# A change to a kernel

A Trainium2 kernel in raw Bass. Each change is traced through the code before it is run; then its result is given, and at the end why.

## The inputs

From the reference program:

~~~python
D_MODEL = 1024
BATCH = 1
SEQ = 1024
DEPTH = 2
N_POOL_LAYERS = DEPTH // 2
N_ATTN_LAYERS = DEPTH - N_POOL_LAYERS
POOL_WINDOWS = (2, 4, 8, 16)
N_POOL_GROUPS = len(POOL_WINDOWS)
POOL_GROUP_WIDTH = D_MODEL // N_POOL_GROUPS
HEAD_DIM = 64
N_HEADS = D_MODEL // HEAD_DIM
Q_BLOCK = 128
ATTN_SCALE = HEAD_DIM ** -0.5
NEG_BIG = -1e30
N_GROUPS = 4
EXPERTS_PER_GROUP = 4
N_EXPERTS = N_GROUPS * EXPERTS_PER_GROUP
TOP_K = 2
D_EXPERT = D_MODEL // 4
EPS = 1e-6
kernel_name = "yoco_pool_fox_hmoe_trunk"
_drawn_inputs = setup_inputs
def setup_inputs(seed: int = 0) -> dict:
    key = jax.random.key(seed)
    ks = jax.random.split(key, 21)
    f32 = jnp.float32
    D = D_MODEL
    HD_ALL = N_HEADS * HEAD_DIM
    GW = POOL_GROUP_WIDTH
    def nrm(k, shape, fan_in):
        return jax.random.normal(k, shape, f32) * fan_in ** -0.5
    def gain(k, shape):
        return 1.0 + 0.02 * jax.random.normal(k, shape, f32)
    return {
        "x": jax.random.normal(ks[0], (BATCH, SEQ, D), f32),
        "mix_norm": gain(ks[1], (DEPTH, D)),
        "ffn_norm": gain(ks[2], (DEPTH, D)),
        "pool_w": nrm(ks[3], (N_POOL_LAYERS, N_POOL_GROUPS, GW, GW), GW),
        "pool_scale": 0.5 + 0.05 * jax.random.normal(ks[4], (N_POOL_LAYERS, D), f32),
        "kv_norm": gain(ks[5], (D,)),
        "w_k": nrm(ks[6], (D, HD_ALL), D),
        "w_v": nrm(ks[7], (D, HD_ALL), D),
        "w_f": nrm(ks[8], (D, N_HEADS), D),
        "b_f": 2.0 + 0.5 * jax.random.normal(ks[9], (N_HEADS,), f32),
        "w_q": nrm(ks[10], (N_ATTN_LAYERS, D, HD_ALL), D),
        "w_o": nrm(ks[11], (N_ATTN_LAYERS, HD_ALL, D), HD_ALL),
        "router_g": nrm(ks[12], (DEPTH, D, N_GROUPS), D),
        "router_g_b": 0.01 * jax.random.normal(ks[13], (DEPTH, N_GROUPS), f32),
        "router_e": nrm(ks[14], (DEPTH, D, N_EXPERTS), D),
        "router_e_b": 0.01 * jax.random.normal(ks[15], (DEPTH, N_EXPERTS), f32),
        "w_gate": nrm(ks[16], (DEPTH, N_EXPERTS, D, D_EXPERT), D),
        "w_up": nrm(ks[17], (DEPTH, N_EXPERTS, D, D_EXPERT), D),
        "w_down": nrm(ks[18], (DEPTH, N_EXPERTS, D_EXPERT, D), D_EXPERT),
        "final_norm": gain(ks[19], (D,)),
    }
def setup_inputs(seed=0):
    import zlib
    import numpy as np
    out = dict(_drawn_inputs(seed))
    spreads = {}
    factors = {'kv_norm': 3.462, 'router_g_b': 4.47, 'router_e_b': 3.584, 'final_norm': 2.836}
    for name, (base, spread) in spreads.items():
        noise = np.random.default_rng([zlib.crc32(name.encode()), seed]).standard_normal(out[name].shape)
        drawn = base * np.exp(spread * noise) if base else spread * noise
        out[name] = __import__('jax').numpy.asarray(drawn.astype(out[name].dtype))
    for name, factor in factors.items():
        out[name] = (out[name] * factor).astype(out[name].dtype)
    return out
~~~

## The kernel

This version passes the check below. Parts that the changes do not touch are left out, as marked.

~~~python
import concourse.bass as bass
from concourse import mybir
F32 = mybir.dt.float32
F32R = mybir.dt.float32r
BF16 = mybir.dt.bfloat16
I32 = mybir.dt.int32
U32 = mybir.dt.uint32
ALU = mybir.AluOpType
ACT = mybir.ActivationFunctionType
AX = mybir.AxisListType
P = 128
S = 1024
D = 1024
T = S // P
K = D // P
HEADS, HD = 16, 64
# ... lines 17 to 19 left out
NE = G * E
FE = 256
KF = FE // P
TOPK = 2
BLOCKS = (TOPK * S + NE * (P - 1)) // P
# ... lines 25 to 28 left out
CH = 2048
# ... lines 30 to 32 left out
def trunk(nc, x, mix_norm, ffn_norm, pool_w, pool_scale, kv_norm, w_k, w_v, w_f, b_f, w_q, w_o,
          router_g, router_g_b, router_e, router_e_b, w_gate, w_up, w_down, final_norm, out):
    start = (nc.sbuf_base + 31) // 32 * 32
    REG = 32768
    R = [start, start + REG, start + 2 * REG]
    RAW0 = start + 3 * REG
    SPL0 = RAW0 + 6 * CH * 4
    SMALL0 = SPL0 + 6 * CH * 4
    small_at = [SMALL0]
    def at(name, shape, dtype, offset):
        return nc.alloc_sbuf_tensor_at(name, shape, dtype, offset=offset)
# ... lines 44 to 48 left out
    def small(name, shape, dtype=F32):
        t = at(name, shape, dtype, small_at[0])
        small_at[0] += size(shape, dtype)
        return t
# ... lines 53 to 60 left out
    w_hi = at("w_hi", [P, 3, CH], F32R, SPL0)
    w_lo = at("w_lo", [P, 3, CH], F32R, SPL0 + 3 * CH * 4)
    ident = small("ident", [P, P])
    ones = small("ones", [P, P])
    before = small("before", [P, P])
    upto = small("upto", [P, P])
# ... lines 67 to 69 left out
    stage = small("stage", [P, 4, 512], F32R)
    sumsq = small("sumsq", [P, T])
    inv = small("inv", [P, T])
    halfneg = small("halfneg", [P, T])
    gain_kv = small("gain_kv", [P, K])
    gain_q = small("gain_q", [P, K])
# ... lines 76 to 82 stand in the diff
    idx_now = small("idx_now", [P, 2], I32)
    idle = small("idle", [P, 1])
    limit = nc.sbuf_usable_end
    assert small_at[0] <= limit, small_at[0] - limit
    h0 = at("h0", [P, T, D], F32, R[0])
    h1 = at("h1", [P, T, D], F32, R[2])
    pool_x = at("pool_x", [P, T, D], F32, R[1])
    (band, band0, band_prev, dT_hi, dT_lo, gain_bc0, scale_bc, idx_row) = pack([
        ("band", [P, 4, P], F32), ("band0", [P, 4, P], F32), ("band_prev", [P, 4, P], F32),
# ... lines 92 to 97 stand in the diff
        m = {}
        def put(specs, offset, lim):
            for (name, shape, dtype), t in zip(specs, pack([(f"{n}_{L}", s, d) for n, s, d in specs], offset, lim)):
# ... lines 101 to 118 stand in the diff
    io4 = small("io4", [P, 4])
    thr = small("thr", [P, T])
    tokid = small("tokid", [P, T])
    assert small_at[0] <= limit, small_at[0] - limit
    hT_hi = at("hT_hi", [P, K, S], F32R, R[1])
    hT_lo = at("hT_lo", [P, K, S], F32R, R[2])
    (q1, q2, k1, k2) = pack([(n, [P, 2, S], F32R) for n in ("q1", "q2", "k1", "k2")], R[1], R[2])
    val = at("val", [P, T, D], F32, R[0])
    o_tok = at("o_tok", [P, T, D], F32, R[2])
    probs = at("probs", [P, 2, S], F32, RAW0 + 2 * CH * 4)
    probsT = at("probsT", [P, 2, S], F32, RAW0 + 3 * CH * 4)
# ... lines 130 to 136 stand in the diff
    ps = nc.alloc_psum_tensor("ps", [P, 8, 512], F32)
    def banks(a, n=1):
        return ps[:, a:a + n, :].rearrange("p b n -> p (b n)")
    xn_d = nc.dram_tensor("xn_d", [S, D], F32)
    y_d = nc.dram_tensor("y_d", [BLOCKS * P, D], F32)
    h_d = nc.dram_tensor("h_d", [S, D], F32)
# ... lines 143 to 146 left out
    def sem(name):
        return nc.alloc_semaphore(name=name)
    consts = sem("consts")
    x_in = [sem(f"x_in{t}") for t in range(T)]
    gains_in = sem("gains_in")
    loaded = [[sem(f"loaded{s}_{q}") for q in range(2)] for s in range(3)]
    hi_done = [sem(f"hi_done{s}") for s in range(3)]
    lo_done = [sem(f"lo_done{s}") for s in range(3)]
    used = [sem(f"used{s}") for s in range(3)]
# ... lines 156 to 158 left out
    sq_done = sem("sq_done")
    inv_done = sem("inv_done")
# ... lines 161 to 163 left out
    barrier = sem("barrier")
# ... lines 165 to 190 left out
    act_done = sem("act_done")
    aT_ps = sem("aT_ps")
    aT_hi_done = sem("aT_hi_done")
# ... lines 194 to 203 stand in the diff
    hT_lo_done = sem("hT_lo_done")
    wf_done = sem("wf_done")
# ... lines 206 to 212 stand in the diff
    ones_out = sem("ones_out")
    v_ps = sem("v_ps")
    v_done = sem("v_done")
# ... lines 216 to 237 left out
    PROJ = []
# ... lines 239 to 243 left out
    M_MOE1 = tuple(nxt)
# ... lines 245 to 249 left out
    def load(sp, s, m, par, parts, needed=None):
        sp_wait(sp, lo_done[s], m, -1)
        if needed is not None:
            sp.sem_inc(slot_free, 1)
# ... lines 254 to 266 left out
    def hi(act, s, m, par, gain=None):
        act.wait_ge(loaded[s][par], loaded_value(m, par))
        sp_wait(act, used[s], m, 0)
        src = raw[:, raw_slot(s, par), :]
        if gain is None:
            return act.activation(w_hi[:, s, :], src, ACT.Copy).then_inc(hi_done[s], 1)
        n = CH // K
        for k in range(K):
            ins = act.activation(w_hi[:, s, k * n:(k + 1) * n], src[:, k * n:(k + 1) * n], ACT.Copy,
                                 scale=gain[:, k:k + 1])
        ins.then_inc(hi_done[s], 1)
    def lo(dve, s, m, par, gain=None):
        dve.wait_ge(hi_done[s], m + 1)
        src = raw[:, raw_slot(s, par), :]
        if gain is None:
            return dve.tensor_tensor(w_lo[:, s, :], src, w_hi[:, s, :].bitcast(F32), ALU.subtract)\
                      .then_inc(lo_done[s], 1)
        n = CH // K
        for k in range(K):
            ins = dve.scalar_tensor_tensor(out=w_lo[:, s, k * n:(k + 1) * n], in0=src[:, k * n:(k + 1) * n],
                                           scalar=gain[:, k:k + 1],
                                           in1=w_hi[:, s, k * n:(k + 1) * n].bitcast(F32),
                                           op0=ALU.mult, op1=ALU.subtract)
        ins.then_inc(lo_done[s], 1)
    def three(pe, o, a_hi, a_lo, b_hi, b_lo, first, last):
        pe.matmul(o, a_hi, b_hi, start=first, stop=False)
        pe.matmul(o, a_hi, b_lo, start=False, stop=False)
        return pe.matmul(o, a_lo, b_hi, start=False, stop=last)
    n_barrier = {}
    def meet(eng, key):
        n_barrier[key] = n_barrier.get(key, 0) + 1
        eng.drain().then_inc(barrier, 1)
        eng.wait_ge(barrier, 4 * n_barrier[key])
# ... lines 300 to 322 left out
    def count(eng, *counts):
        eng.drain()
        for sems, n in counts:
            for sm in sems:
                eng.sem_inc(sm, n)
# ... lines 328 to 335 left out
    def bc(ap, shape):
        return ap.to_broadcast(shape)
    block = nc.Block()
    block.__enter__()
    def sp_moe(sp, L):
# ... lines 341 to 356 left out
        def store_y(b, par):
            sp.wait_ge(y_act, L * BLOCKS + b + 1)
            sp.dma_start(y_d[bass.ds(b * P, P), :], m["y"][:, par, :]).then_inc(y_out[par], 16)
# ... lines 360 to 364 left out
        def skip(b):
            for by_parity in loaded:
                for q in range(2):
                    sp.sem_inc(by_parity[q], 32)
            for q in range(2):
                sp.sem_inc(y_out[q], 16)
        def skip_last():
            sp.sem_inc(y_out[0], 32)
            sp.sem_inc(y_out[1], 16)
# ... lines 374 to 377 left out
    def proj_load(sp, i):
        w = (w_v, w_k, w_q[0], w_o[0])[i // 4]
        s, m = PROJ[i]
        c = i % 4
        src = w.rearrange("(p k) n -> p k n", k=K)[:, :, c * 256:(c + 1) * 256]
        load(sp, s, m, m % 2, [src[:, 0:4, :], src[:, 4:8, :]])
    @block.sync
    def _(sp):
        for t in range(T):
            sp.dma_start(h0[:, t, :], x[0, t * P:(t + 1) * P, :]).then_inc(x_in[t], 16)
            if t == 0:
                sp.dma_start(gain_bc0[:, :], mix_norm[0:1, :].partition_broadcast(P)).then_inc(gains_in, 16)
            if t == 2:
                pw = pool_w[0].rearrange("g (c p) d -> p g c d", p=P)
                for j in range(2):
                    dst = raw[:, 0, j * CH // 2:(j + 1) * CH // 2].rearrange("p (g c d) -> p g c d", g=2, c=2)
                    sp.dma_start(dst, pw[:, 2 * j:2 * j + 2, :, :]).then_inc(loaded[0][0], 16)
# ... lines 395 to 401 stand in the diff
        for L in range(2):
            m = moe_mem[L]
            sp.wait_ge(barrier, 4 * (1 if L == 0 else 4))
            for dst, src in ((m["gain"][:, :], ffn_norm[L:L + 1, :].partition_broadcast(P)),
                             (m["wr"][:, :, 0:G], router_g[L].rearrange("(p k) n -> p k n", k=K)),
                             (m["wr"][:, :, G:G + NE], router_e[L].rearrange("(p k) n -> p k n", k=K)),
                             (m["br"][:, 0:G], router_g_b[L:L + 1, :].partition_broadcast(P)),
                             (m["br"][:, G:G + NE], router_e_b[L:L + 1, :].partition_broadcast(P))):
                sp.dma_start(dst, src).then_inc(gains_in, 16)
# ... lines 411 to 422 stand in the diff
                  .then_inc(ones_out, 16)
            for half in range(2):
                cols = slice(512 * half, 512 * half + 512)
                sp.wait_ge(f_lo_done, half + 1)
                for row, j, d in ((66, 0, q2_d), (67, 1, q2_d), (64, 2, k2_d), (65, 3, k2_d)):
                    sp.dma_start(d[:, row, cols], stage[0:HEADS, j, :].bitcast(F32)).then_inc(f_out, 16)
            for i in range(4, 7):
                proj_load(sp, i)
            for c in range(8):
                proj_load(sp, 7 + c)
                for u in range(4):
                    n = 4 * c + u
                    i, par = n // 2 % 8, n % 2
                    half = n % 2
# ... lines 437 to 440 left out
                    sp.dma_start(full[2 * i:2 * i + 2, :, cols].rearrange("h d n -> (h d) n"),
                                 stage[:, 2 * par + jf, :].bitcast(F32)).then_inc(kq_out[par], 16)
                    for z in range(2):
                        sp.dma_start(aug[2 * i + z, 0:HD, cols],
                                     stage[HD * z:HD * z + HD, 2 * par + ja, :].bitcast(F32)).then_inc(kq_out[par], 16)
            proj_load(sp, 15)
            for q in range(2):
# ... lines 448 to 454 stand in the diff
                                 (q1[HD:P, par, :], ql_d[bass.ds(hd, 1), :, :]),
                                 (k1[0:HD, par, :], kh_d[bass.ds(hd, 1), :, :]),
                                 (k1[HD:P, par, :], kh_d[bass.ds(hd, 1), :, :]),
# ... lines 458 to 465 left out
                load_head(hd + 2, 0)
                sp.wait_ge(qk_ps, hd * T + 2 * T)
                load_head(hd + 3, 1)
# ... lines 469 to 475 stand in the diff
            sp.dma_start(out[0, t * P:(t + 1) * P, :], fin_out[:, t % 4, :]).then_inc(out_done[t % 4], 16)
        for q in range(4):
            sp.wait_ge(out_done[q], 16 * T // 4)
# ... lines 479 to 483 left out
    def rsqrt_tile(pool, t):
        n_inv[0] += 1
        pool.wait_ge(sq_done, n_inv[0])
        link(pool, "pool", pool.tensor_scalar(sumsq[:, t:t + 1], sumsq[:, t:t + 1], 1.0 / D, EPS, ALU.mult, ALU.add))
        pool.tensor_tensor(inv[:, t:t + 1], sumsq[:, t:t + 1], halfneg[:, t:t + 1], ALU.pow).then_inc(inv_done, 1)
    def pool_moe(pool, L):
# ... lines 490 to 495 left out
        def gather(b, par):
            if not isinstance(b, int) or b >= 2:
                pool.wait_ge(xT_ps, L * BLOCKS + b - 1)
            sp_wait(pool, idle_done, L * BLOCKS + b, 0)
            pool.tensor_copy(idx_now[:, par:par + 1], m["tok_i"][:, bass.ds(b, 1)]).then_inc(idx_done, 1)
            pool.wait_ge(idx_done, L * BLOCKS + b + 1)
            pool.tensor_tensor(idle[:, :], halfneg[:, 0:1], halfneg[:, 0:1], ALU.add).then_inc(idle_done, 1)
            pool.indirect_dma_start(
                out=m["xg"][:, par, :], out_offset=None, in_=xn_d[:, :],
                in_offset=bass.IndirectOffsetOnAxis(ap=idx_now[:, par:par + 1].bitcast(U32), axis=0),
# ... lines 506 to 508 left out
                gather(b + 1, 1 - par)
        gather(0, 0)
        blocks(pool, L, body, lambda b: count(pool, ((idx_done, idle_done), 2)), lambda: None,
# ... lines 512 to 525 stand in the diff
        pool.memset(ones[:, :], 1.0)
        pool.memset(ident[:, :], 0.0)
# ... lines 528 to 555 left out
        last.then_inc(consts, 1)
        for t in range(T):
# ... lines 558 to 572 stand in the diff
        N = L * BLOCKS
        h = (h0, h1)[L]
        for t in range(T):
            if t:
                act.wait_ge(sq_done, T * (1 + 2 * L) + t)
            act.activation(m["junk"][:, :], h[:, t, :], ACT.Square, accum_out=sumsq[:, t:t + 1]).then_inc(sq_done, 1)
# ... lines 579 to 581 left out
        for j in range(2):
            act.wait_ge(soft_in, 2 * L + j + 1)
            if j == 0:
                act.activation(m["t4"][:, :, :], m["t4"][:, :, :], ACT.Exp).then_inc(soft_out, 1)
            else:
                act.activation(m["e2"][:, :], m["e2"][:, :], ACT.Exp).then_inc(soft_out, 1)
        def xT_hi_(b, par):
            act.wait_ge(xT_ps, N + b + 1)
            if not isinstance(b, int) or b >= 2:
                act.wait_ge(used[1], base[1] + b - 1)
            act.activation(m["xT_hi"][:, par, :], banks(2, 2), ACT.Copy).then_inc(xT_hi_done, 1)
        def aT_hi_(b):
            act.wait_ge(aT_ps, N + b + 1)
            sp_wait(act, used[2], base[2] + b, 0)
            act.activation(m["aT_hi"][:, :], ps[:, 4, 0:FE], ACT.Copy).then_inc(aT_hi_done, 1)
        def y_copy(b, par):
            act.wait_ge(used[2], base[2] + b + 1)
            if not isinstance(b, int) or b >= 2:
                act.wait_ge(y_out[par], y_count(L, b, par))
            act.activation(m["y"][:, par, :], banks(5, 2), ACT.Copy).then_inc(y_act, 1)
        mask = fresh_mask(act, L)
        def body(b, par, first, last):
            def middle():
                act.wait_ge(used[1], base[1] + b + 1)
                if not first:
                    act.wait_ge(act_done, N + b)
                act.activation(m["silu"][:, :], ps[:, par, 0:FE], ACT.Silu).then_inc(silu_done, 1)
# ... lines 609 to 642 left out
    def router_T(act, m, L, t):
        act.wait_ge(rT_ps, T * L + t + 1)
        sp_wait(act, lg_ps, T * L + t, 0)
        act.activation(m["rT"][:, :], banks(2, 2) if t % 2 else banks(0, 2), ACT.Copy).then_inc(rT_done, 1)
    @block.scalar
    def _(act):
        act.dma_start(scale_bc[:, :], pool_scale[0:1, :].partition_broadcast(P)).then_inc(gains_in, 16)
        for t in range(T):
            act.wait_ge(x_in[t], 16)
            act.activation(pool_x[:, t, :], h0[:, t, :], ACT.Square, accum_out=sumsq[:, t:t + 1]).then_inc(sq_done, 1)
        act.wait_ge(pool_w_scaled, 1)
        act.activation(w_hi[:, 0, :], raw[:, 0, :], ACT.Copy).then_inc(hi_done[0], 1)
        for t in range(T):
            act.wait_ge(dT_ps, t + 1)
            if t >= 1:
                act.wait_ge(py_ps, t)
            act.activation(dT_hi[:, :, :].rearrange("p k n -> p (k n)"), banks(2 * (t % 2), 2), ACT.Copy)\
# ... lines 660 to 699 stand in the diff
            if n >= 2:
                act.wait_ge(kq_out[n % 2], 48 * (n // 2))
            elif n == 0:
                act.wait_ge(f_out, 128)
            scale = 1.0 if n < 16 else HD ** -0.5
            act.activation(stage[:, 2 * (n % 2), :], ps[:, n % 4, :], ACT.Copy, scale=scale).then_inc(kq_hi_done, 1)
# ... lines 706 to 710 left out
        def exp_(hd, i):
# ... lines 712 to 718 left out
            act.activation(probs[:, u, 0:n], banks(2 * u, 2)[:, 0:n], ACT.Exp, bias=neg_max[:, q:q + 1],
                           accum_out=row_sum[:, q:q + 1]).then_inc(exp_done, 1)
        def pT_late(hd, i):
            if ORDER[i] >= 4:
# ... lines 723 to 725 left out
                act.activation(probsT[:, i % 2, 512:512 + n], ps[:, 5, 0:n], ACT.Copy).then_inc(pT_act, 1)
# ... lines 727 to 734 left out
        act.wait_ge(lo_done[0], 36)
        act.wait_ge(lo_done[2], 35)
# ... lines 737 to 742 left out
        for t in range(T):
            act.wait_ge(oT_ps, t + 1)
            act.activation(oT_hi[:, :, t * P:(t + 1) * P], banks(2 * (t % 2), 2).rearrange("p (k n) -> p k n", k=K),
                           ACT.Copy).then_inc(oT_hi_done, 1)
# ... lines 747 to 758 stand in the diff
        h = (h0, h1)[L]
        dve.wait_ge(gains_in, 16 * (11 if L == 0 else 16))
        for t in range(T):
            dve.wait_ge(inv_done, T * (1 + 2 * L) + t + 1)
# ... lines 763 to 765 left out
            dve.scalar_tensor_tensor(out=m["xn"][:, t % 2, :], in0=h[:, t, :], scalar=inv[:, t:t + 1],
                                     in1=m["gain"][:, :], op0=ALU.mult, op1=ALU.mult).then_inc(xn_done, 1)
        def do(ins):
            link(dve, "dve", ins)
# ... lines 770 to 788 left out
        dve.sem_inc(soft_in, 1)
# ... lines 790 to 793 left out
        do(dve.scalar_tensor_tensor(out=m["es"][:, :, :], in0=m["o1"][:, :, :], scalar=3 * NEG, in1=m["es"][:, :, :],
                                    op0=ALU.mult, op1=ALU.add))
        first_max(m["es"][:, :, :], m["m2"], m["gi"], m["o2"][:, :, :])
        do(dve.tensor_tensor(m["e2"][:, :], m["m2"][:, :], m["m1"][:, :], ALU.subtract))
        dve.sem_inc(soft_in, 1)
# ... lines 799 to 805 left out
        dve.sem_inc(sel_done, 1)
# ... lines 807 to 824 left out
        do(dve.scalar_tensor_tensor(out=m["pf"][:, :, :], in0=bc(m["base"][:, :].unsqueeze(1), [P, T, NE]),
                                    scalar=float(P), in1=ps[:, 6, 0:P].rearrange("p (t e) -> p t e", t=T),
                                    op0=ALU.mult, op1=ALU.add))
# ... lines 828 to 835 stand in the diff
        do(dve.tensor_tensor(m["slot_of"][:, :, :], bc(iota_p[:, :].unsqueeze(1), [P, 2 * T, P]),
                             bc(m["part"][:, 0, :].unsqueeze(2), [P, 2 * T, P]), ALU.is_equal))
# ... lines 838 to 844 left out
        dve.tensor_copy(m["tok_i"][:, :], ps[:, 6, 256:256 + NB]).then_inc(tok_done, 1)
        def combine_weights():
            dve.wait_ge(soft_out, 2 * L + 1)
            do(dve.tensor_reduce(m["gw"][:, :], m["t4"][:, :, :], AX.X, ALU.add))
            do(dve.reciprocal(m["gw"][:, :], m["gw"][:, :]))
# ... lines 850 to 857 stand in the diff
               .then_inc(xT_lo_done, 1)
        def aT_lo_(b):
# ... lines 860 to 863 left out
        def body(b, par, first, last):
# ... lines 865 to 886 left out
            with dve.Else():
                count(dve, (lo_done[2:3], 1))
        def skip(b):
# ... lines 890 to 909 stand in the diff
            link(dve, "dve", ins)
        dve.wait_ge(consts, 1)
# ... lines 912 to 920 left out
        dve.wait_ge(gains_in, 16 * 6)
# ... lines 922 to 926 left out
        for t in range(T):
            dve.wait_ge(inv_done, t + 1)
            dve.scalar_tensor_tensor(out=pool_x[:, t, :], in0=h0[:, t, :], scalar=inv[:, t:t + 1],
                                     in1=gain_bc0[:, :], op0=ALU.mult, op1=ALU.mult).then_inc(poolx_done, 1)
        dve.wait_ge(hi_done[0], 1)
        dve.tensor_tensor(w_lo[:, 0, :], raw[:, 0, :], w_hi[:, 0, :].bitcast(F32), ALU.subtract).then_inc(lo_done[0], 1)
        for t in range(T):
            dve.wait_ge(dT_hi_done, t + 1)
            dve.tensor_tensor(dT_lo[:, :, :].rearrange("p k n -> p (k n)"), banks(2 * (t % 2), 2),
                              dT_hi[:, :, :].rearrange("p k n -> p (k n)").bitcast(F32), ALU.subtract)\
               .then_inc(dT_lo_done, 1)
# ... lines 938 to 973 stand in the diff
            dve.wait_ge(kq_hi_done, n + 1)
            scale = 1.0 if n < 16 else HD ** -0.5
# ... lines 976 to 990 left out
        def pT_early(hd, i):
            dve.wait_ge(pT_ps, hd * T + i + 1)
            n = min(ORDER[i] + 1, 4) * P
            dve.tensor_copy(probsT[:, i % 2, 0:n], ps[:, 4, 0:n]).then_inc(pT_dve, 1)
        def o_(hd, i):
# ... lines 996 to 999 left out
            dve.tensor_scalar(o_tok[:, ORDER[i], bass.ds(hd * HD, HD)], ps[:, 6 + u, 0:HD], row_inv[:, u:u + 1], None,
                              ALU.mult).then_inc(o_done, 1)
# ... lines 1002 to 1020 left out
        for t in range(T):
            dve.wait_ge(oT_hi_done, t + 1)
            dve.tensor_tensor(oT_lo[:, :, t * P:(t + 1) * P], banks(2 * (t % 2), 2).rearrange("p (k n) -> p k n", k=K),
                              oT_hi[:, :, t * P:(t + 1) * P].bitcast(F32), ALU.subtract).then_inc(oT_lo_done, 1)
        for c in range(4):
            if c == 1:
                lo(dve, *PROJ[15], PROJ[15][1] % 2)
            for t in range(T):
                n = T * c + t
                if c == 0:
                    dve.wait_ge(h_back[t], 16)
                dve.wait_ge(op_ps, n + 1)
# ... lines 1033 to 1047 stand in the diff
            ins = pe.transpose(dst[:, k * P:(k + 1) * P], src[:, k:n * P:n], ident[:, :])
        return ins
    def pe_moe(pe, L):
# ... lines 1051 to 1053 left out
        pe.wait_ge(gains_in, 16 * (11 if L == 0 else 16))
# ... lines 1055 to 1073 left out
        pe.matmul(ps[:, 6, P:P + NE], ones[:, :], m["cum"][:, T, :], start=True, stop=True).then_inc(rank_ps, 1)
# ... lines 1075 to 1083 left out
        def gate_up(b, par, s):
            pe.wait_ge(lo_done[s], base[s] + b + 1)
# ... lines 1086 to 1096 left out
            ins.then_inc(used[s], 1)
# ... lines 1098 to 1101 left out
        def down(b):
            pe.wait_ge(lo_done[2], base[2] + b + 1)
# ... lines 1104 to 1111 left out
            ins.then_inc(used[2], 1)
# ... lines 1113 to 1131 left out
    def _(pe):
# ... lines 1133 to 1147 left out
        for t in range(T):
# ... lines 1149 to 1151 left out
            if t == 0:
                pe.wait_ge(lo_done[0], 1)
# ... lines 1154 to 1160 left out
                                c == 0, c == 1)
            ins.then_inc(py_ps, 1)
            if t == T - 1:
# ... lines 1164 to 1214 stand in the diff
            for r in range(2):
                for half in range(2):
                    n = 4 * c + 2 * r + half
# ... lines 1218 to 1224 stand in the diff
                        ins = three(pe, ps[:, n % 4, :], w_hi[:, s, w], w_lo[:, s, w], hT_hi[:, k, tok],
                                    hT_lo[:, k, tok], k == 0, k == K - 1)
                    ins.then_inc(kq_ps, 1)
            pe.drain().then_inc(used[s], 1)
# ... lines 1229 to 1287 left out
        for c in range(4):
            s, mm = PROJ[12 + c]
            pe.wait_ge(lo_done[s], mm + 1)
            for t in range(T):
# ... lines 1292 to 1296 left out
                for k in range(K):
                    w = slice(k * 256, (k + 1) * 256)
                    ins = three(pe, ps[:, 4 + n % 4, 0:256], oT_hi[:, k, t * P:(t + 1) * P],
                                oT_lo[:, k, t * P:(t + 1) * P], w_hi[:, s, w], w_lo[:, s, w], k == 0, k == K - 1)
                ins.then_inc(op_ps, 1)
# ... lines 1302 to 1308 stand in the diff
def kernel(**inputs):
    import numpy as np
    import concourse.bacc as bacc
# ... lines 1312 to 1322 left out
~~~

## The check

Each version is built for the chip and then run in the instruction-level simulator with its race detector on. The run must end, and the outputs must be finite and agree with the reference within bounds. A version can fail by a data race, a semaphore race, a deadlock, NaN or inf, wrong values, a read of memory that it has not written, or a refusal by the build. The simulator fills memory that was never written with NaN and refuses most reads of bytes that still belong to an earlier tile.

## Change 1, to the kernel above

~~~diff
--- before.py
+++ after.py
@@ -76,7 +76,7 @@
     wf_raw = small("wf_raw", [P, K, HEADS])
     wf_hi = small("wf_hi", [P, K, HEADS], F32R)
     wf_lo = small("wf_lo", [P, K, HEADS], F32R)
-    bf_bc = small("bf_bc", [P, HEADS])
+    bf_col = small("bf_col", [P, 1])
     neg_max = small("neg_max", [P, 4])
     row_sum = small("row_sum", [P, 4])
     row_inv = small("row_inv", [P, 2])
@@ -92,6 +92,9 @@
         ("dT_hi", [P, K, P], F32R), ("dT_lo", [P, K, P], F32R),
         ("gain_bc0", [P, D], F32), ("scale_bc", [P, D], F32), ("idx_row", [P, P], F32)],
         R[2], R[2] + REG)
+    wt = small("wt", [P, 2, T])
+    pos_i = small("pos_i", [P, 2, T], I32)
+    yg = [at(f"yg{n}", [P, 2, D], F32, SPL0 + slot * CH * 4) for n, slot in enumerate((0, 2, 3, 5))]
     moe_mem = []
     for L in range(2):
         A, B = (R[1], R[2]) if L == 0 else (R[1], R[0])
@@ -101,18 +104,18 @@
                 m[name] = t
         put([("xn", [P, 2, D], F32), ("xg", [P, 2, D], F32), ("xT_hi", [P, 2, D], F32R),
              ("xT_lo", [P, 2, D], F32R)], A, A + REG)
-        put([("yg", [P, 4, D], F32), ("slot_of", [P, 2 * T, P], F32), ("junk", [P, D], F32)], A, A + REG)
+        put([("slot_of", [P, 2 * T, P], F32), ("junk", [P, D], F32)], A + 4 * D * 4, A + REG)
         put([("y", [P, 2, D], F32), ("gain", [P, D], F32), ("rT", [P, D], F32), ("act", [P, FE], F32),
              ("silu", [P, FE], F32), ("aT_hi", [P, FE], F32R), ("aT_lo", [P, FE], F32R),
              ("wr", [P, K, G + NE], F32), ("br", [P, G + NE], F32), ("lg", [P, T, G + NE], F32),
              ("gm", [P, T], F32), ("t4", [P, T, G], F32), ("gi", [P, T], F32), ("og", [P, T, G], F32),
              ("gw", [P, T], F32), ("t16", [P, T, NE], F32), ("es", [P, T, E], F32),
              ("m1", [P, T], F32), ("m2", [P, T], F32), ("o1", [P, T, E], F32), ("o2", [P, T, E], F32),
-             ("e2", [P, T], F32), ("wt", [P, 2, T], F32),
+             ("e2", [P, T], F32),
              ("s1", [P, T, NE], F32), ("s2", [P, T, NE], F32), ("sel", [P, T, NE], F32),
              ("cum", [P, T + 1, NE], F32), ("cmp", [P, NB * NE], F32), ("nb", [P, NE], F32),
              ("end", [P, NE], F32), ("base", [P, NE], F32), ("zero", [P, NE], F32), ("pf", [P, T, NE], F32),
-             ("pos", [P, 2, T], F32), ("pos_i", [P, 2, T], I32), ("part_i", [P, 2, 2 * T], I32),
+             ("pos", [P, 2, T], F32), ("part_i", [P, 2, 2 * T], I32),
              ("part", [P, 2, 2 * T], F32), ("blk_of", [P, 2 * T, NB], F32),
              ("tok_i", [P, NB], I32), ("tab", [P, 3, NB], F32), ("tab_i", [P, 3, NB], I32), ("bit", [P, NB], F32)], B, B + REG)
         moe_mem.append(m)
@@ -130,7 +133,8 @@
     oT_hi = at("oT_hi", [P, K, S], F32R, R[1])
     oT_lo = at("oT_lo", [P, K, S], F32R, R[0])
     xhat = at("xhat", [P, 2, D], F32, RAW0 + 2 * CH * 4)
-    zf = at("zf", [P, 3, T * HEADS], F32, RAW0 + 3 * CH * 4)
+    square = at("square", [P, D], F32, RAW0 + 3 * CH * 4)
+    zf = at("zf", [P, 2, S], F32, RAW0 + 3 * CH * 4)
     fin_gain = at("fin_gain", [P, D], F32, R[1])
     fin_out = at("fin_out", [P, 4, D], F32, R[1] + 4096)
     fin_junk = at("fin_junk", [P, D], F32, R[1] + 5 * 4096)
@@ -194,10 +198,10 @@
     aT_lo_done = sem("aT_lo_done")
     y_act = sem("y_act")
     y_out = [sem("y_out0"), sem("y_out1")]
-    y_back = [sem("y_back0"), sem("y_back1")]
+    y_back = [sem(f"y_back{q}") for q in range(4)]
     y_added = sem("y_added")
     xhat_done = sem("xhat_done")
-    h_spilled = sem("h_spilled")
+    h_spilled = [sem(f"h_spilled{t}") for t in range(T)]
     h_back = [sem(f"h_back{t}") for t in range(T)]
     hT_ps = sem("hT_ps")
     hT_hi_done = sem("hT_hi_done")
@@ -206,7 +210,6 @@
     z_ps = sem("z_ps")
     zf_dve = sem("zf_dve")
     zf_act = sem("zf_act")
-    f_ps = sem("f_ps")
     f_hi_done = sem("f_hi_done")
     f_lo_done = sem("f_lo_done")
     f_out = sem("f_out")
@@ -395,7 +398,7 @@
         sp.dma_start(gain_kv[:, :], kv_norm.rearrange("(p k) -> p k", k=K)).then_inc(gains_in, 16)
         sp.dma_start(gain_q[:, :], mix_norm[1].rearrange("(p k) -> p k", k=K)).then_inc(gains_in, 16)
         sp.dma_start(wf_raw[:, :, :], w_f.rearrange("(p k) n -> p k n", k=K)).then_inc(gains_in, 16)
-        sp.dma_start(bf_bc[:, :], b_f.unsqueeze(0).partition_broadcast(P)).then_inc(gains_in, 16)
+        sp.dma_start(bf_col[0:HEADS, :], b_f.unsqueeze(1)).then_inc(gains_in, 16)
         sp.wait_ge(consts, 1)
         sp.dma_start(y_d[LEAST * P:, :].rearrange("(p b) (c n) -> p (b c) n", p=P, n=P),
                      bc(ones[:, :].unsqueeze(1), [P, (BLOCKS - LEAST) * D // P, P])).then_inc(y_cleared, 16)
@@ -411,12 +414,12 @@
             sp_moe(sp, L)
             if L == 1:
                 break
-            for i in range(3):
-                proj_load(sp, i)
-            sp.wait_ge(y_added, T)
+            proj_load(sp, 0)
             for t in range(T):
-                sp.dma_start(h_d[t * P:(t + 1) * P, :], h0[:, t, :]).then_inc(h_spilled, 16)
-            proj_load(sp, 3)
+                sp.wait_ge(y_added, t + 1)
+                sp.dma_start(h_d[t * P:(t + 1) * P, :], h0[:, t, :]).then_inc(h_spilled[t], 16)
+                if t in (3, 5, 7):
+                    proj_load(sp, (t - 1) // 2)
             for d, row in ((q2_d, HD), (q2_d, HD + 1), (k2_d, HD + 2), (k2_d, HD + 3)):
                 sp.dma_start(d[:, row, :].rearrange("h (c n) -> h c n", n=P),
                              ones[0:HEADS, :].unsqueeze(1).to_broadcast([HEADS, S // P, P]))\
@@ -448,7 +451,6 @@
                 sp.wait_ge(kq_out[q], 48 * 16)
             sp.wait_ge(f_out, 128)
             sp.wait_ge(ones_out, 64)
-            sp.wait_ge(h_spilled, 16 * T)
             sp.wait_ge(barrier, 4 * 2)
             def load_head(hd, par):
                 for dst, src in ((q1[0:HD, par, :], q2_d[bass.ds(hd, 1), 0:HD, :]),
@@ -469,7 +471,7 @@
             for t in range(T):
                 sp.wait_ge(oT_ps, t + 1)
                 sp.dma_start(h1[:, t, :], h_d[t * P:(t + 1) * P, :]).then_inc(h_back[t], 16)
-        sp.wait_ge(barrier, 4 * 5)
+        sp.wait_ge(used[1], M_MOE1[1] + BLOCKS)
         sp.dma_start(fin_gain[:, :], final_norm.unsqueeze(0).partition_broadcast(P)).then_inc(gains_in, 16)
         for t in range(T):
             sp.wait_ge(fin_done, t + 1)
@@ -512,14 +514,20 @@
                lambda: count(pool, ((idx_done, idle_done), 1)))
         pool.wait_ge(y_out[0], 16 * 16 * (L + 1))
         pool.wait_ge(y_out[1], 16 * 15 * (L + 1))
-        for t in range(T):
-            if t >= 2:
-                pool.wait_ge(y_added, T * L + t - 1)
+        def gather_y(t):
+            if t >= 4:
+                pool.wait_ge(y_added, T * L + t - 3)
             for j in range(2):
                 pool.indirect_dma_start(
-                    out=m["yg"][:, 2 * (t % 2) + j, :], out_offset=None, in_=y_d[:, :],
-                    in_offset=bass.IndirectOffsetOnAxis(ap=m["pos_i"][:, j, t:t + 1].bitcast(U32), axis=0),
-                ).then_inc(y_back[t % 2], 16)
+                    out=yg[t % 4][:, j, :], out_offset=None, in_=y_d[:, :],
+                    in_offset=bass.IndirectOffsetOnAxis(ap=pos_i[:, j, t:t + 1].bitcast(U32), axis=0),
+                ).then_inc(y_back[t % 4], 16)
+        for t in range(4):
+            gather_y(t)
+        for t in range(T):
+            if t + 4 < T:
+                gather_y(t + 4)
+            rsqrt_tile(pool, t)
     @block.gpsimd
     def _(pool):
         pool.memset(halfneg[:, :], -0.5)
@@ -558,15 +566,10 @@
             rsqrt_tile(pool, t)
         meet(pool, "pool")
         pool_moe(pool, 0)
-        for t in range(T):
-            rsqrt_tile(pool, t)
         meet(pool, "pool")
         meet(pool, "pool")
         meet(pool, "pool")
         pool_moe(pool, 1)
-        meet(pool, "pool")
-        for t in range(T):
-            rsqrt_tile(pool, t)
     def act_moe(act, L):
         m = moe_mem[L]
         base = M_MOE[L]
@@ -660,40 +663,61 @@
                .then_inc(dT_hi_done, 1)
         meet(act, "act")
         act_moe(act, 0)
-        for t in range(T):
-            act.wait_ge(y_added, t + 1)
+        hi(act, *PROJ[0], PROJ[0][1] % 2, gain_kv)
+        for t in range(T + 2):
+            if t < T:
+                act.wait_ge(y_added, t + 1)
+                if t:
+                    act.wait_ge(sq_done, 2 * T + t)
+                act.activation(square[:, :], h0[:, t, :], ACT.Square, accum_out=sumsq[:, t:t + 1])\
+                   .then_inc(sq_done, 1)
+            if 1 <= t <= T:
+                if t >= 3:
+                    act.wait_ge(hT_ps, t - 2)
+                act.wait_ge(inv_done, 2 * T + t)
+                act.activation(xhat[:, (t - 1) % 2, :], h0[:, t - 1, :], ACT.Copy, scale=inv[:, t - 1:t])\
+                   .then_inc(xhat_done, 1)
             if t >= 2:
                 act.wait_ge(hT_ps, t - 1)
-            act.activation(xhat[:, t % 2, :], h0[:, t, :], ACT.Square, accum_out=sumsq[:, t:t + 1]).then_inc(sq_done, 1)
-            act.wait_ge(inv_done, 2 * T + t + 1)
-            act.wait_ge(sq_done, 2 * T + t + 1)
-            act.activation(xhat[:, t % 2, :], h0[:, t, :], ACT.Copy, scale=inv[:, t:t + 1]).then_inc(xhat_done, 1)
-            act.wait_ge(hT_ps, t + 1)
-            act.wait_ge(y_added, T)
-            act.activation(hT_hi[:, :, t * P:(t + 1) * P], banks(2 * (t % 2), 2).rearrange("p (k n) -> p k n", k=K),
-                           ACT.Copy).then_inc(hT_hi_done, 1)
+                act.activation(hT_hi[:, :, (t - 2) * P:(t - 1) * P],
+                               banks(2 * (t % 2), 2).rearrange("p (k n) -> p k n", k=K), ACT.Copy)\
+                   .then_inc(hT_hi_done, 1)
+        def v_copy(c, t):
+            n = T * c + t
+            act.wait_ge(v_ps, n + 1)
+            if c == 0:
+                act.wait_ge(h_spilled[t], 16)
+                act.wait_ge(xhat_done, t + 1)
+            act.activation(val[:, t, c * 256:(c + 1) * 256], ps[:, 4 + n % 4, 0:256], ACT.Copy).then_inc(v_done, 1)
+        for t in range(4):
+            v_copy(0, t)
+        act.wait_ge(y_added, T)
+        hi(act, *PROJ[1], PROJ[1][1] % 2, gain_kv)
+        for t in range(4, T):
+            v_copy(0, t)
         act.wait_ge(gains_in, 16 * 11)
         for k in range(K):
             act.activation(wf_hi[:, k, :], wf_raw[:, k, :], ACT.Copy, scale=gain_kv[:, k:k + 1]).then_inc(wf_done, 1)
-        for i in range(3):
-            hi(act, *PROJ[i], PROJ[i][1] % 2, gain_kv)
+        hi(act, *PROJ[2], PROJ[2][1] % 2, gain_kv)
+        hi(act, *PROJ[3], PROJ[3][1] % 2, gain_kv)
         act.wait_ge(zf_dve, 1)
-        act.activation(zf[:, 1, :], zf[:, 1, :], ACT.Exp, scale=-1.0).then_inc(zf_act, 1)
+        act.activation(zf[0:HEADS, 1, :], zf[0:HEADS, 1, :], ACT.Exp, scale=-1.0).then_inc(zf_act, 1)
         act.wait_ge(zf_act, 1)
-        act.activation(zf[:, 1, :], zf[:, 1, :], ACT.Ln, bias=1.0).then_inc(zf_act, 1)
-        act.wait_ge(h_spilled, 16 * T)
-        for c in range(4):
+        act.activation(zf[0:HEADS, 1, :], zf[0:HEADS, 1, :], ACT.Ln, bias=1.0).then_inc(zf_act, 1)
+        for t in range(T):
+            v_copy(1, t)
+        hi(act, *PROJ[4], PROJ[4][1] % 2, gain_kv)
+        for half in range(2):
+            act.wait_ge(zf_dve, 2)
+            if half:
+                act.wait_ge(f_out, 64)
+                act.wait_ge(f_lo_done, 1)
+            act.activation(stage[0:HEADS, 0, :], zf[0:HEADS, 0, 512 * half:512 * half + 512], ACT.Copy)\
+               .then_inc(f_hi_done, 1)
+        for c in range(2, 4):
             for t in range(T):
-                n = T * c + t
-                act.wait_ge(v_ps, n + 1)
-                act.activation(val[:, t, c * 256:(c + 1) * 256], ps[:, n % 4, 0:256], ACT.Copy).then_inc(v_done, 1)
+                v_copy(c, t)
             hi(act, *PROJ[c + 3], PROJ[c + 3][1] % 2, gain_kv)
-            if c == 0:
-                for half in range(2):
-                    act.wait_ge(f_ps, 1)
-                    if half:
-                        act.wait_ge(f_out, 64)
-                    act.activation(stage[0:HEADS, 0, :], ps[0:HEADS, 6 + half, :], ACT.Copy).then_inc(f_hi_done, 1)
         hi_next = 7
         for n in range(32):
             act.wait_ge(kq_ps, n + 1)
@@ -747,12 +771,12 @@
         hi(act, *PROJ[15], PROJ[15][1] % 2)
         meet(act, "act")
         act_moe(act, 1)
-        meet(act, "act")
-        for t in range(T):
+        for t in range(T):
+            act.wait_ge(y_added, T + t + 1)
             if t:
                 act.wait_ge(sq_done, 4 * T + t)
             act.activation(fin_junk[:, :], h1[:, t, :], ACT.Square, accum_out=sumsq[:, t:t + 1]).then_inc(sq_done, 1)
-    def dve_moe(dve, L):
+    def dve_moe(dve, L, follow):
         m = moe_mem[L]
         base = M_MOE[L]
         N = L * BLOCKS
@@ -828,8 +852,8 @@
         for j, s_ in enumerate(("s1", "s2")):
             do(dve.tensor_tensor(m["t16"][:, :, :], m["pf"][:, :, :], m[s_][:, :, :], ALU.mult))
             do(dve.tensor_reduce(m["pos"][:, j, :], m["t16"][:, :, :], AX.X, ALU.add))
-        do(dve.tensor_copy(m["pos_i"][:, :, :], m["pos"][:, :, :]))
-        flat_i = m["pos_i"][:, :, :].rearrange("p j t -> p (j t)")
+        do(dve.tensor_copy(pos_i[:, :, :], m["pos"][:, :, :]))
+        flat_i = pos_i[:, :, :].rearrange("p j t -> p (j t)")
         do(dve.tensor_scalar(m["part_i"][:, 0, :], flat_i, P - 1, None, ALU.bitwise_and))
         do(dve.tensor_scalar(m["part_i"][:, 1, :], flat_i, 7, None, ALU.arith_shift_right))
         do(dve.tensor_copy(m["part"][:, :, :], m["part_i"][:, :, :]))
@@ -850,8 +874,8 @@
             dve.wait_ge(soft_out, 2 * L + 2)
             do(dve.tensor_scalar(m["m1"][:, :], m["e2"][:, :], 1.0, None, ALU.add))
             do(dve.reciprocal(m["m1"][:, :], m["m1"][:, :]))
-            do(dve.tensor_tensor(m["wt"][:, 0, :], m["m1"][:, :], m["gw"][:, :], ALU.mult))
-            do(dve.tensor_tensor(m["wt"][:, 1, :], m["wt"][:, 0, :], m["e2"][:, :], ALU.mult))
+            do(dve.tensor_tensor(wt[:, 0, :], m["m1"][:, :], m["gw"][:, :], ALU.mult))
+            do(dve.tensor_tensor(wt[:, 1, :], wt[:, 0, :], m["e2"][:, :], ALU.mult))
         def xT_lo_(b, par):
             dve.wait_ge(xT_hi_done, N + b + 1)
             dve.tensor_tensor(m["xT_lo"][:, par, :], banks(2, 2), m["xT_hi"][:, par, :].bitcast(F32), ALU.subtract)\
@@ -890,20 +914,23 @@
             count(dve, ((aT_lo_done, xT_lo_done, *lo_done, act_done), 2))
         def skip_last():
             count(dve, ((xT_lo_done, *lo_done[0:2]), 1), ((lo_done[2], act_done), 2), ((aT_lo_done,), 3))
+        combine_weights()
         lo(dve, 0, base[0], base[0] % 2)
         lo(dve, 1, base[1], base[1] % 2)
         xT_lo_(0, 0)
         blocks(dve, L, body, skip, lambda: aT_lo_(BLOCKS - 1), skip_last)
-        combine_weights()
-        for t in range(T):
-            dve.wait_ge(y_back[t % 2], 128 * L + 32 * (t // 2 + 1))
+        if L == 0:
+            lo(dve, *PROJ[0], PROJ[0][1] % 2, gain_kv)
+        for t in range(T):
+            dve.wait_ge(y_back[t % 4], 64 * L + 32 * (t // 4 + 1))
             for j in range(2):
-                ins = dve.scalar_tensor_tensor(out=h[:, t, :], in0=m["yg"][:, 2 * (t % 2) + j, :],
-                                               scalar=m["wt"][:, j, t:t + 1], in1=h[:, t, :],
+                ins = dve.scalar_tensor_tensor(out=h[:, t, :], in0=yg[t % 4][:, j, :],
+                                               scalar=wt[:, j, t:t + 1], in1=h[:, t, :],
                                                op0=ALU.mult, op1=ALU.add)
                 if j == 0:
                     do(ins)
             ins.then_inc(y_added, 1)
+            follow(t)
     @block.vector
     def _(dve):
         def do(ins):
@@ -938,36 +965,40 @@
             dve.wait_ge(py_ps, t + 1)
             dve.tensor_tensor(h0[:, t, :], h0[:, t, :], banks(4 + 2 * (t % 2), 2), ALU.add).then_inc(h_done, 1)
         meet(dve, "dve")
-        dve_moe(dve, 0)
-        for t in range(T):
+        def hT_lo_(t):
             dve.wait_ge(hT_hi_done, t + 1)
             dve.tensor_tensor(hT_lo[:, :, t * P:(t + 1) * P], banks(2 * (t % 2), 2).rearrange("p (k n) -> p k n", k=K),
                               hT_hi[:, :, t * P:(t + 1) * P].bitcast(F32), ALU.subtract).then_inc(hT_lo_done, 1)
+        dve_moe(dve, 0, lambda t: hT_lo_(t - 3) if t >= 3 else None)
+        for t in range(T - 3, T):
+            hT_lo_(t)
+        lo(dve, *PROJ[1], PROJ[1][1] % 2, gain_kv)
         for k in range(K):
             dve.wait_ge(wf_done, K)
             dve.scalar_tensor_tensor(out=wf_lo[:, k, :], in0=wf_raw[:, k, :], scalar=gain_kv[:, k:k + 1],
                                      in1=wf_hi[:, k, :].bitcast(F32), op0=ALU.mult, op1=ALU.subtract)\
                .then_inc(wf_done, 1)
-        for i in range(3):
-            lo(dve, *PROJ[i], PROJ[i][1] % 2, gain_kv)
+        lo(dve, *PROJ[2], PROJ[2][1] % 2, gain_kv)
+        lo(dve, *PROJ[3], PROJ[3][1] % 2, gain_kv)
         dve.wait_ge(z_ps, 1)
-        zt = "p (t n) -> p t n"
-        do(dve.tensor_tensor(zf[:, 0, :].rearrange(zt, t=T), ps[:, 4, 0:P].rearrange(zt, t=T),
-                             bc(bf_bc[:, :].unsqueeze(1), [P, T, HEADS]), ALU.add))
-        do(dve.tensor_scalar(zf[:, 2, :], zf[:, 0, :], 0.0, None, ALU.min))
-        dve.scalar_tensor_tensor(out=zf[:, 1, :], in0=zf[:, 0, :], scalar=-1.0, in1=zf[:, 0, :],
-                                 op0=ALU.mult, op1=ALU.max).then_inc(zf_dve, 1)
+        z, lf, ln_ = banks(0, 2)[0:HEADS, :], zf[0:HEADS, 0, :], zf[0:HEADS, 1, :]
+        do(dve.tensor_scalar(lf, z, bf_col[0:HEADS, :], None, ALU.add))
+        do(dve.scalar_tensor_tensor(out=ln_, in0=lf, scalar=-1.0, in1=lf, op0=ALU.mult, op1=ALU.max))
+        dve.sem_inc(zf_dve, 1)
+        do(dve.tensor_scalar(lf, lf, 0.0, None, ALU.min))
         dve.wait_ge(zf_act, 2)
-        dve.tensor_tensor(zf[:, 0, :], zf[:, 2, :], zf[:, 1, :], ALU.subtract).then_inc(zf_dve, 1)
-        lo(dve, *PROJ[3], PROJ[3][1] % 2, gain_kv)
+        dve.tensor_tensor_scan(lf, lf, ln_, 0.0, ALU.add, ALU.subtract).then_inc(zf_dve, 1)
+        lo(dve, *PROJ[4], PROJ[4][1] % 2, gain_kv)
         for half in range(2):
             dve.wait_ge(f_hi_done, half + 1)
-            do(dve.tensor_tensor(stage[0:HEADS, 1, :], ps[0:HEADS, 6 + half, :],
+            if half:
+                dve.wait_ge(f_out, 64)
+            do(dve.tensor_tensor(stage[0:HEADS, 1, :], lf[:, 512 * half:512 * half + 512],
                                  stage[0:HEADS, 0, :].bitcast(F32), ALU.subtract))
             do(dve.tensor_scalar(stage[0:HEADS, 2, :], stage[0:HEADS, 0, :].bitcast(F32), -1.0, None, ALU.mult))
             dve.tensor_scalar(stage[0:HEADS, 3, :], stage[0:HEADS, 1, :].bitcast(F32), -1.0, None, ALU.mult)\
                .then_inc(f_lo_done, 1)
-        for i in range(4, 7):
+        for i in range(5, 7):
             lo(dve, *PROJ[i], PROJ[i][1] % 2, gain_kv)
         lo_next = 7
         for n in range(32):
@@ -1033,15 +1064,16 @@
                 hv = h1[:, t, c * 256:(c + 1) * 256]
                 dve.tensor_tensor(hv, hv, ps[:, 4 + n % 4, 0:256], ALU.add).then_inc(op_done, 1)
         meet(dve, "dve")
-        dve_moe(dve, 1)
-        meet(dve, "dve")
-        dve.wait_ge(gains_in, 16 * 17)
-        for t in range(T):
+        def final(t):
             dve.wait_ge(inv_done, 4 * T + t + 1)
+            if t == 0:
+                dve.wait_ge(gains_in, 16 * 17)
             if t >= 4:
                 dve.wait_ge(out_done[t % 4], 16)
             dve.scalar_tensor_tensor(out=fin_out[:, t % 4, :], in0=h1[:, t, :], scalar=inv[:, t:t + 1],
                                      in1=fin_gain[:, :], op0=ALU.mult, op1=ALU.mult).then_inc(fin_done, 1)
+        dve_moe(dve, 1, lambda t: final(t - 1) if t else None)
+        final(T - 1)
     def transposes(pe, src, bank, n):
         dst = banks(bank, 2) if n * P > 512 else ps[:, bank, :]
         for k in range(n):
@@ -1164,51 +1196,41 @@
                 pe.drain().then_inc(used[0], 1)
         meet(pe, "pe")
         pe_moe(pe, 0)
-        for t in range(T):
-            pe.wait_ge(xhat_done, t + 1)
-            if t >= 2:
-                pe.wait_ge(hT_lo_done, t - 1)
-            transposes(pe, xhat[:, t % 2, :], 2 * (t % 2), K).then_inc(hT_ps, 1)
-        pe.wait_ge(hT_lo_done, T)
+        def v_tile(c, t):
+            s, mm = PROJ[c]
+            n = T * c + t
+            if n >= 4:
+                pe.wait_ge(v_done, n - 3)
+            for k in range(K):
+                w = slice(k * 256, (k + 1) * 256)
+                ins = three(pe, ps[:, 4 + n % 4, 0:256], hT_hi[:, k, t * P:(t + 1) * P],
+                            hT_lo[:, k, t * P:(t + 1) * P], w_hi[:, s, w], w_lo[:, s, w], k == 0, k == K - 1)
+            ins.then_inc(v_ps, 1)
+        for t in range(T + 3):
+            if t < T:
+                pe.wait_ge(xhat_done, t + 1)
+                if t >= 2:
+                    pe.wait_ge(hT_lo_done, t - 1)
+                transposes(pe, xhat[:, t % 2, :], 2 * (t % 2), K).then_inc(hT_ps, 1)
+            if t == 3:
+                pe.wait_ge(lo_done[PROJ[0][0]], PROJ[0][1] + 1)
+            if t >= 3:
+                pe.wait_ge(hT_lo_done, t - 2)
+                v_tile(0, t - 3)
+        pe.drain().then_inc(used[PROJ[0][0]], 1)
         pe.wait_ge(wf_done, 2 * K)
-        for t in range(T):
+        for half in range(2):
+            tok = slice(512 * half, 512 * half + 512)
             for k in range(K):
-                ins = three(pe, ps[:, 4, t * HEADS:(t + 1) * HEADS], hT_hi[:, k, t * P:(t + 1) * P],
-                            hT_lo[:, k, t * P:(t + 1) * P], wf_hi[:, k, :], wf_lo[:, k, :], k == 0, k == K - 1)
+                ins = three(pe, ps[0:HEADS, half, :], wf_hi[:, k, :], wf_lo[:, k, :], hT_hi[:, k, tok],
+                            hT_lo[:, k, tok], k == 0, k == K - 1)
         ins.then_inc(z_ps, 1)
-        def v_tiles(c):
+        for c in range(1, 4):
             s, mm = PROJ[c]
             pe.wait_ge(lo_done[s], mm + 1)
             for t in range(T):
-                n = T * c + t
-                if n >= 4:
-                    pe.wait_ge(v_done, n - 3)
-                for k in range(K):
-                    w = slice(k * 256, (k + 1) * 256)
-                    ins = three(pe, ps[:, n % 4, 0:256], hT_hi[:, k, t * P:(t + 1) * P], hT_lo[:, k, t * P:(t + 1) * P],
-                                w_hi[:, s, w], w_lo[:, s, w], k == 0, k == K - 1)
-                ins.then_inc(v_ps, 1)
+                v_tile(c, t)
             pe.drain().then_inc(used[s], 1)
-        v_tiles(0)
-        pe.wait_ge(zf_dve, 2)
-        for half in range(2):
-            o = ps[0:HEADS, 6 + half, :]
-            for j in range(4 * half + 4):
-                lf = zf[:, 0, j * HEADS:(j + 1) * HEADS]
-                first = max(0, j - 4 * half)
-                if j >= 4 * half:
-                    pe.matmul(o[:, first * P:(first + 1) * P], lf, upto[:, :], start=(j == 0), stop=False,
-                              skip_group_check=True)
-                    for c in range(first + 1, 4):
-                        pe.matmul(o[:, c * P:(c + 1) * P], lf, ones[:, :], start=False, stop=False,
-                                  skip_group_check=True)
-                else:
-                    for c in range(4):
-                        pe.matmul(o[:, c * P:(c + 1) * P], lf, ones[:, :], start=(j == 0 and c == 0), stop=False,
-                                  skip_group_check=True)
-        pe.drain().then_inc(f_ps, 1)
-        for c in range(1, 4):
-            v_tiles(c)
         for c in range(8):
             s, mm = PROJ[4 + c]
             pe.wait_ge(lo_done[s], mm + 1)
@@ -1218,7 +1240,7 @@
                     if n >= 4:
                         pe.wait_ge(kq_lo_done, n - 3)
                     elif n == 0:
-                        pe.wait_ge(v_done, 4 * T)
+                        pe.wait_ge(zf_dve, 1)
                     for k in range(K):
                         w = slice(k * 256 + r * P, k * 256 + (r + 1) * P)
                         tok = slice(512 * half, 512 * half + 512)
@@ -1302,7 +1324,6 @@
             pe.drain().then_inc(used[s], 1)
         meet(pe, "pe")
         pe_moe(pe, 1)
-        meet(pe, "pe")
     block.__exit__(None, None, None)
 _INS = ['x', 'mix_norm', 'ffn_norm', 'pool_w', 'pool_scale', 'kv_norm', 'w_k', 'w_v', 'w_f', 'b_f', 'w_q', 'w_o',
         'router_g', 'router_g_b', 'router_e', 'router_e_b', 'w_gate', 'w_up', 'w_down', 'final_norm']
~~~

### Trace

1. Hunks in order.
   - SBUF: `bf_col` replaces `bf_bc`. `wt`/`pos_i` become shared small tiles. Four `yg` tiles lie on `SPL0` slots 0, 2, 3, 5. `slot_of`/`junk` keep their places in A. `square` and `zf` [P,2,S] start at `RAW0 + 3*CH*4`.
   - Semaphores: `y_back` x4, `h_spilled` x8, `f_ps` removed.
   - SP: bias load into a column; proj loads 0 to 3 are spread through the spills; the single `h_spilled` wait goes; `fin_gain` waits on `used[1]`.
   - Pool: gather depth is 4, and `rsqrt_tile` is inside `pool_moe`.
   - Act: pipelined norm/transpose, `v_copy`, reordered `hi` calls, scan-based f staging. The meet after MoE 1 goes.
   - DVE: `follow` hooks, early `combine_weights`, `tensor_tensor_scan`, `lo(PROJ[4])` before staging.
   - PE: `v_tile` on banks 4-7, z into banks 0-1, prefix matmuls removed.

2. Space. `bf_bc` was 64 bytes a partition and `bf_col` is 4; `wt` and `pos_i` add 64 each. Growth is about 70 bytes before padding, so no sum is needed. `zf` is 2*1024*4 = 8192 bytes, exactly one raw slot. Each `yg` is 2*1024*4 = 8192, exactly one split slot. In region A, `slot_of` is 16*128*4 = 8192 and `junk` 4096, from offset 16384, ending at 28672 of 32768.

3. Do the gathers overwrite live split weights? `yg` 0..3 cover `w_hi[0]`, `w_hi[2]`, `w_lo[0]`, `w_lo[2]`. The first gather follows the `y_out` totals, 16*16 and 16*15, so every block of y that ran is stored. Each y store follows `y_act`, which follows `used[2]` for its block. Reuse: `gather_y(4)` waits `y_added` 1 and `gather_y(7)` waits 4, so slot t%4 has been consumed. The `y_back` counts are two gathers of 16 each: t=0 waits 32, t=7 waits 64, and layer 1 t=0 waits 96. These agree. `hi(PROJ[0])` would be safe only in s=1; the `PROJ` table is left out, so this is unresolved.

4. Early norm pipeline, by hand. Act t=0 waits `y_added` 1 and squares into `square`; Pool's `rsqrt_tile(0)` gives `inv_done` 17. Act t=1 squares tile 1, then waits 17 and writes `xhat[0]`. At t=2 it writes `xhat[1]`, waits `hT_ps` 1, and copies transposed tile 0. DVE at follow(3) waits `hT_hi_done` 1, which needs only `y_added` 3. At follow(7) it waits `hT_hi_done` 5, and tile 7 has already been added. Last trip, Act t=9: `hT_ps` 8. PE issues those transposes at its t=7, before `v_tile(0,4)` blocks on `v_done` 1. No cycle arises here.

5. Does `v_copy(0,t)` overwrite h0 early? It waits `h_spilled[t]` 16 and `xhat_done` t+1. The spill itself follows `y_added` t+1. For t below 4, DVE has finished adding that tile. The readers of the tile, the spill and Act's Square and scaling, have ended. `hi(PROJ[1])` follows `y_added` 8, hence all `yg` reads.

6. PSUM. Bank 5's last MoE reader is Act's `y_copy`; `v_tile(0,1)` comes after `xhat_done`, which Act produces later than that copy. z uses banks 0-1 after `v_tile(0,7)` waited `hT_lo_done` 8, so the DVE and Act reads of transposes are over. z has M=16 and N=512 fp32, one bank per half. Kq tiles 0 and 1 reuse banks 0-1 at `zf_dve` 1, and that increment follows the bias add reading z. Banks 2-3 are idle by then.

7. The f path. z is [16, 1024] on partitions 0-15 and the bias column has those 16 partitions. `tensor_tensor_scan` with add then subtract gives state + min(z,0) - ln(1+exp(-|z|)), which is a cumulative log-sigmoid. `zf_act` 2 guards the Ln result, and `zf_dve` 2 comes from the scan. The values look sound.

8. Where does `PROJ[4]` get its raw data? In the SP stream, `proj_load(sp, 0)` runs first. Then `if t in (3, 5, 7): proj_load(sp, (t - 1) // 2)` gives indices 1, 2, 3. Next come the ones stores, then
   `for half in range(2): ... sp.wait_ge(f_lo_done, half + 1)`
   and its stores, and only then `for i in range(4, 7): proj_load(sp, i)`. So tile 4's load is issued after `f_lo_done` reaches 2.

9. Who raises `f_lo_done`? Only the DVE staging loop, after `dve.wait_ge(f_hi_done, half + 1)`. `f_hi_done` comes only from Act's staging copy of `zf`. On Act, the lines before that copy are `for t in range(T): v_copy(1, t)` and `hi(act, *PROJ[4], PROJ[4][1] % 2, gain_kv)`. `hi` opens with `act.wait_ge(loaded[s][par], loaded_value(m, par))`, the arrival of tile 4.

10. Can that wait be met without SP's load? The body of `loaded_value` is left out. The wait is the guard that a tile's own load has landed, and MoE skip increments stand in only for skipped MoE loads, layer 0's before this phase and layer 1's after it in SP's stream. Tiles 0 to 3 carry their own pairs of `s` and `m`, and no later load on the tile's slot and parity can run. So Act stops at `hi(PROJ[4])`, with `f_hi_done` 0.

11. DVE is caught too. `lo(dve, *PROJ[4], ...)` precedes its staging loop and waits `hi_done[s]` for tile 4. The old Act staged half 0 and half 1 inside c==0 after `hi(PROJ[3])`, and the old DVE took `lo(PROJ[3])` before staging and `lo(4..6)` after it. The new order moves tile 4 ahead of staging on both engines, while SP's order is unchanged. The cycle is: SP at `f_lo_done` 1, DVE at `hi_done` for tile 4, Act at `loaded` for tile 4, SP's `proj_load(4)` behind its own wait. PE advances through v column 3 only as far as banks and `v_done` allow, and supplies nothing to any of the three.

12. Remaining places, briefly. Layer 1: `gather_y(7)` waits `y_added` 12, and DVE reaches it with `final(1)` needing `inv_done` 34, which Pool has issued by then. `fin_gain` in R[1] waits on the last gate/up use of block inputs, and `yg` no longer lies there. Neither place is reached.

13. Weighing. The cycle of steps 8 to 11 is met on every schedule, in the first pass through the K/V phase, and nothing printed before it shows an unordered access. The unseen `PROJ` table is a lesser uncertainty. The forecast is that the run stops with SP, Act and DVE waiting on each other.

Verdict before the run: it deadlocks (chance of passing: 3 in 100).

### Result

The version deadlocked.

~~~text
DeadlockException: Deadlock detected!
simulate(): machine quiescent with 51 timeline(s) still parked — deadlock:
  core 0 I-1910: parked on SemWait { wait: SyncWait { sync_type: semaphore, id: 133, ant_name: Some("barrier"), wait_mode: sem_ge_imm, wait_value: Some(8), wait_reg: None }, receive_overhead_ns: 8 }
  core 0 I-2774: parked on SemWait { wait: SyncWait { sync_type: semaphore, id: 114, ant_name: Some("loaded2_0"), wait_mode: sem_ge_imm, wait_value: Some(544), wait_reg: None }, receive_overhead_ns: 4 }
  core 0 I-4519: parked on SemWait { wait: SyncWait { sync_type: semaphore, id: 118, ant_name: Some("hi_done2"), wait_mode: sem_ge_imm, wait_value: Some(33), wait_reg: None }, receive_overhead_ns: 7 }
[cut]
~~~

## Trying a fix

Steps 8 to 11 found it: `hi_done2` at 33 is DVE's `lo` of `PROJ[4]` with m=32, and `loaded2_0` at 544 is Act's `hi` of that tile. Tile 4 must follow staging on both engines, since SP loads it there.

~~~diff
--- before.py
+++ after.py
@@ -707,5 +707,4 @@
         for t in range(T):
             v_copy(1, t)
-        hi(act, *PROJ[4], PROJ[4][1] % 2, gain_kv)
         for half in range(2):
             act.wait_ge(zf_dve, 2)
@@ -715,4 +714,5 @@
             act.activation(stage[0:HEADS, 0, :], zf[0:HEADS, 0, 512 * half:512 * half + 512], ACT.Copy)\
                .then_inc(f_hi_done, 1)
+        hi(act, *PROJ[4], PROJ[4][1] % 2, gain_kv)
         for c in range(2, 4):
             for t in range(T):
@@ -989,5 +989,4 @@
         dve.wait_ge(zf_act, 2)
         dve.tensor_tensor_scan(lf, lf, ln_, 0.0, ALU.add, ALU.subtract).then_inc(zf_dve, 1)
-        lo(dve, *PROJ[4], PROJ[4][1] % 2, gain_kv)
         for half in range(2):
             dve.wait_ge(f_hi_done, half + 1)
@@ -999,5 +998,5 @@
             dve.tensor_scalar(stage[0:HEADS, 3, :], stage[0:HEADS, 1, :].bitcast(F32), -1.0, None, ALU.mult)\
                .then_inc(f_lo_done, 1)
-        for i in range(5, 7):
+        for i in range(4, 7):
             lo(dve, *PROJ[i], PROJ[i][1] % 2, gain_kv)
         lo_next = 7
~~~

Staging now needs only the scan, `f_hi_done`, `f_lo_done` and `f_out`, so SP reaches `proj_load` of tile 4 and Act and DVE then split it. Every count and address stays, and SP's order still keeps that load behind the readers of `xhat` and `zf`. The remaining risk is a second fault in the attention phase or the new layer 1 tail, which the deadlock kept from running; left-out lines leave that open. Chance of passing: 82 in 100.

The patched version passed the check.

The pass confirms that tile 4's place caused the stop; the patched version was not run on a chip. It cures the cycle, and gives up converting tile 4 ahead of staging. "Tile 4 must follow staging" is too strong: by the printed waits SP could instead load it before its `f_lo_done` waits, once its raw slot is free; which slot that is stands in left-out lines. "Staging now needs only the scan" is false: Act also runs `v_copy(1, t)` first. No run tested the Act or DVE hunk alone.

## Why change 1 failed

The rule is in the code: a cycle of waits forms when each wait's only producer sits behind another of the waits. In the passing kernel SP also issued tile 4's load after the `f_lo_done` waits, but Act staged both halves after `hi` of tile 3, and DVE after `lo(dve, *PROJ[3], ...)`. A chip would hang too (not run): the Trainium skill's "Debugging Trainium Hangs" names unsatisfiable semaphore waits as a cause.

The trace in hindsight. The forecast was right. Steps 8 to 10 decided it: SP loads tile 4 only after its `f_lo_done` waits, and Act's `hi` of tile 4 precedes the copy that raises `f_hi_done`, without which DVE cannot raise `f_lo_done`.

Step 11 is false at "PE advances through v column 3". Act parks after `v_copy(1, t)`, so `v_done` stays 16. `pe.wait_ge(v_done, n - 3)` passes up to n = 19, that is c = 2, t = 3, and c = 3 never begins. The finding does not depend on it.

Step 10 rested on the left-out `loaded_value`, and step 3 left the slot of `PROJ[0]` open. The message settles the former: the awaited load count never arrives. It does not print the slot of `PROJ[0]`, though the patched version keeps that placement and passed. No second fault was named, and none showed.

To carry over. When a change moves a wait ahead of other work in one engine's stream, check that what satisfies the wait does not itself stand, directly or through other engines, behind a wait on that work. Here the moved wait was for tile 4's load, and SP issued that load behind a wait on the staging.
